# A change to a kernel

A Trainium2 kernel in raw Bass. Each change is traced through the code before it is run; then its result is given, and at the end why.

## The inputs

From the reference program:

~~~python
D_MODEL = 1024
BATCH = 1
SEQ = 128
DEPTH = 2
DEC_BATCH = 1
DEC_SEQ = 128
PAST_LEN = 128
GRID_W = 64
D_RWKV = 512
RWKV_HEAD = 64
N_RWKV_HEADS = D_RWKV // RWKV_HEAD
LORA_W = 64
LORA_A = 64
LORA_G = 128
RWKV_COLS = (D_RWKV, D_RWKV, D_RWKV, LORA_W, LORA_W, LORA_A, LORA_A, LORA_G)
D_RWKV_PROJ = 3 * D_RWKV + 2 * LORA_W + 2 * LORA_A + LORA_G
DECAY_SCALE = math.exp(-0.5)
GN_EPS = 64e-5
D_HYENA = 512
HYENA_ORDER = 2
HYENA_EMB = 33
HYENA_BANDS = (HYENA_EMB - 1) // 2
HYENA_HIDDEN = 64
HYENA_SHORT = 3
HYENA_FAST_DECAY = 0.3
HYENA_SLOW_DECAY = 1.5
HYENA_TARGET = 1e-2
D_HYENA_PROJ = (HYENA_ORDER + 1) * D_HYENA
N_BRANCH = 2
D_IN_PROJ = D_RWKV_PROJ + D_HYENA_PROJ + N_BRANCH * D_MODEL
D_FF = 2816
N_EXPERTS = 8
TOP_K = 2
D_FF_EXPERT = 1408
N_DENSE = (DEPTH + 1) // 2
N_MOE = DEPTH // 2
N_MOD = 6
DEEPNORM_ALPHA = (2 * DEPTH) ** 0.25
DEEPNORM_BETA = (8 * DEPTH) ** -0.25
LN_EPS = 1e-5
POS_BASE = 10000.0
N_KEYS = 48
~~~

The reference program's inputs, by name, type and shape:

~~~text
x_prompt: float32 [1, 128, 1024]
x_sample: float32 [1, 128, 1024]
c: float32 [1, 1024]
state_wkv: float32 [1, 2, 2, 8, 64, 64]
c_ctx: float32 [1024]
w_ada: float32 [2, 1024, 6144]
b_ada: float32 [2, 6144]
w_in: float32 [2, 1024, 5504]
rwkv_mu: float32 [2, 2, 1920]
rwkv_w0: float32 [2, 2, 512]
rwkv_w2: float32 [2, 2, 64, 512]
rwkv_a0: float32 [2, 2, 512]
rwkv_a2: float32 [2, 2, 64, 512]
rwkv_g2: float32 [2, 128, 512]
rwkv_k_k: float32 [2, 512]
rwkv_k_a: float32 [2, 512]
rwkv_r_k: float32 [2, 8, 64]
rwkv_gn_w: float32 [2, 512]
rwkv_gn_b: float32 [2, 512]
hy_conv_w: float32 [2, 3, 1536]
hy_conv_b: float32 [2, 1536]
hy_f1: float32 [2, 33, 64]
hy_fb1: float32 [2, 64]
hy_f2: float32 [2, 64, 64]
hy_fb2: float32 [2, 64]
hy_f3: float32 [2, 64, 2048]
hy_skip: float32 [2, 2, 512]
w_pa: float32 [2, 512, 1024]
w_pb: float32 [2, 512, 1024]
w_o: float32 [2, 1024, 1024]
ln_g: float32 [2, 2, 1024]
ln_b: float32 [2, 2, 1024]
ffn_w_in: float32 [1, 1024, 5632]
ffn_w_out: float32 [1, 2816, 1024]
router_w: float32 [1, 1024, 8]
router_b: float32 [1, 8]
exp_w_in: float32 [1, 8, 1024, 2816]
exp_w_out: float32 [1, 8, 1408, 1024]
~~~

## The kernel

This version passes the check below. Parts that the changes do not touch are left out, as marked.

~~~python
import math
from contextlib import ExitStack
import numpy as np
import concourse.bass as bass
from concourse import mybir
F32 = mybir.dt.float32
F32R = mybir.dt.float32r
U8 = mybir.dt.uint8
ALU = mybir.AluOpType
ACT = mybir.ActivationFunctionType
AX = mybir.AxisListType
P = 128
D = 1024
KB = D // P
T = 128
G = 2
TOK = G * T
LAYERS = 2
DR = 512
NH, HD = 8, 64
RB = 15
# ... lines 22 to 25 left out
GN_EPS = 64e-5
LN_EPS = 1e-5
ALPHA = (2 * LAYERS) ** 0.25
D_FF = 2816
FF_E = 1408
NE = 8
EMB, HID = 33, 64
# ... lines 33 to 38 stand in the diff
NREF = 2
OUTPUT = REFINE + 1 + 2 * NREF
STEPS = OUTPUT + 2
CLOCK_OF = [0, 2, 3] + list(range(5, STEPS + 2))
HALF = (CLOCK_OF[-1] + 1) // 2
FILL_TO = 19
# ... lines 45 to 50 left out
def shape_constants():
# ... lines 52 to 89 left out
    return {"c_ident": f4(np.eye(P)), "c_tri": f4(tri), "c_dft": f4(dft), "c_masks": f4(masks), "c_level": f4(level),
# ... lines 91 to 103 stand in the diff
            items += [("ht", *turned, 0), ("ht", *turned, 1), ("ht_done", *turned)]
        return items + [("affine", l, w)]
    sched += [("ht", 0, 0, 0), ("ht", 0, 0, 1), ("ht_done", 0, 0)]
# ... lines 107 to 130 stand in the diff
                    continue
                sched.append(("scan", l, b, CLOCK_OF.index(clock - b * HALF)))
                slot += 1
                sched += [item for due, item in pending if due <= slot]
# ... lines 135 to 151 stand in the diff
        sched += [("barrier",), ("sine", l, 0), ("gn", l, 0), rest[0][0], ("sine", l, 1), rest[0][1], ("gn", l, 1),
# ... lines 153 to 163 left out
        sched += norm(l, 1, (l + 1, 0) if l + 1 < LAYERS else None)
# ... lines 165 to 171 stand in the diff
        elif what == "merge":
# ... lines 173 to 176 left out
            tiles += [("gate", *a), ("up", *a)]
# ... lines 178 to 180 left out
def in_blocks(i):
    if i < 7:
        return [2 * i, 2 * i + 1]
    if i == 7:
        return [14]
    return [RB + 2 * (i - 8), RB + 2 * (i - 8) + 1]
class Steps:
    def __init__(self, engine, own):
        self.engine, self.own, self.count, self.also = engine, own, 0, []
# ... lines 190 to 192 left out
    def wait_for(self, other, value):
        self.also.append((other, value))
    def wait(self):
        if self.count:
            self.engine.wait_ge(self.own, self.count)
        for other, value in self.also:
            self.engine.wait_ge(other, value)
        self.also = []
def build(nc, A, y_prompt, y_sample, new_state):
    ctx = ExitStack()
    with ctx:
        cursor = [16512]
        def sb(name, shape, dt=F32, at=None):
            size = int(np.prod(shape[1:])) * (1 if dt == U8 else 4)
            size = (size + 31) // 32 * 32
            if at is None:
                at = cursor[0]
                cursor[0] += size
            return nc.alloc_sbuf_tensor_at(name, shape, dt, offset=at)
# ... lines 212 to 219 left out
        IDENT = sb("IDENT", [P, P])
# ... lines 221 to 235 left out
        BADT = sb("BADT", [P, LAYERS, 48])
# ... lines 237 to 245 stand in the diff
        F2 = sb("F2", [HID, HID])
# ... lines 247 to 262 left out
        RW = at(0, "RW", [P, RB, TOK])
        SGW = at(3840, "SGW", [P, 4, DR])
        VT = at(5888, "VT", [P, G, DR])
        KK = at(6912, "KK", [P, 4, TOK])
        YT = at(6912, "YT", [P, 4, TOK])
# ... lines 268 to 298 left out
        TMP = at(19968, "TMP", [P, 4, TOK])
        TMP2 = at(22016, "TMP2", [P, 4, TOK])
        TMP3 = at(18944, "TMP3", [P, 4, TOK])
        YAH = at(22016, "YAH", [P, 4, TOK], F32R)
        YAL = at(23040, "YAL", [P, 4, TOK], F32R)
        BONUS = at(4096, "BONUS", [P, 4, TOK])
        GATE = at(23040, "GATE", [P, 4, TOK])
# ... lines 306 to 313 left out
        HDT = at(24832, "HDT", [HID, 2, T])
# ... lines 315 to 339 left out
        PS = ctx.enter_context(nc.psum_tensor("PS", [P, 8, 512], F32))
        sched, tiles = schedule()
        NT = len(tiles)
        number = {t: n for n, t in enumerate(tiles)}
        def opening(tile):
            return tile[0] == "ada"
# ... lines 346 to 350 left out
        tile_done = sem("tile_done")
# ... lines 352 to 371 left out
        def tile_source(n):
# ... lines 373 to 383 left out
            elif kind in ("gate", "up"):
                half = D_FF if l % 2 == 0 else FF_E
                c = (kind == "up") * half + i * 256
                src = (A["ffn_w_in"][l // 2] if l % 2 == 0 else A["exp_w_in"][l // 2, e])[:, c:c + w]
# ... lines 388 to 405 stand in the diff
            return read_no[max(n for n, t in enumerate(tiles) if t[0] == "gate" and t[1] == l)]
        def dve_reads_through(l):
            return read_no[max(n for n, t in enumerate(tiles) if t[0] == "up" and t[1] == l)]
# ... lines 409 to 412 left out
        dve_read = sem("dve_read")
        barriers, seen = {}, 0
        for at_, item in enumerate(sched):
            barriers[at_] = seen
            seen += item[0] == "barrier"
        first_of = {}
        for at_, item in enumerate(sched):
# ... lines 420 to 425 left out
        def ev(name):
            if name not in E:
                E[name] = sem(name)
            return E[name]
# ... lines 430 to 462 left out
        def _(pool):
# ... lines 464 to 488 left out
            def keys_of(l, b):
# ... lines 490 to 511 left out
                pool.tensor_scalar(BKE[x][:, :, :], BK[x][:, :, 0, :], EX[x][:, 0, end:end + 1], None, ALU.mult)\
                    .then_inc(ev(f"ends{x}"), 1)
            def stage_wait(item):
# ... lines 515 to 523 stand in the diff
# ... lines 524 to 528 left out
                pool.tensor_tensor(YT[:, :, :], YT[:, :, :], GATE[:, :, :], ALU.mult).then_inc(ev("ya"), 1)
            for l in range(LAYERS):
                if l == 0:
                    layer_params(l)
                if l > 0:
# ... lines 534 to 540 stand in the diff
# ... lines 541 to 543 left out
                stage_wait(("scan", l, 7, STEPS - 1))
# ... lines 545 to 559 left out
        def _(pe):
            mm = pe.matmul
            def ready(n):
                if split(n):
                    pe.wait_ge(hi_ready, 4 * split_no[n] + 4)
                    pe.wait_ge(lo_ready, 4 * split_no[n] + 4)
                else:
                    pe.wait_ge(ring_in[n % RING], 16 * (n // RING + 1))
            def bank_free(n):
                old = last_in_bank[n]
# ... lines 570 to 575 stand in the diff
                k, w = tile_width(n)
                h, s = tile_view(WH, split_no[n] % 2, n), tile_view(WL, split_no[n] % 2, n)
                work = [(b, kb) for b in range(w // P) for kb in range(k)]
                for b, kb in work[len(work) * part // parts:len(work) * (part + 1) // parts]:
# ... lines 580 to 582 left out
                    mm(out, h[:, kb, c], lo[:, kb, :], start=False, stop=False)
                    last = mm(out, s[:, kb, c], hi[:, kb, :], start=False, stop=kb == k - 1)
                if part == parts - 1:
                    last.then_inc(tile_done, 1)
            def cond():
                pe.wait_ge(cond_in, NCOND)
                pe.transpose(PS[:, 2, 0:16], COND[:, :], IDENT[0:16, 0:16]).then_inc(ev("start_ps"), 1)
                pe.wait_ge(ev("cond_silu"), 1)
            def bias():
# ... lines 592 to 596 left out
            def consts():
                pe.wait_ge(const_in, NCONST)
                pe.wait_ge(ev("ones_set"), 1)
# ... lines 600 to 623 stand in the diff
# ... lines 624 to 627 left out
                for kb in range(KB):
                    last = pe.transpose(PS[:, 2 + 2 * g + kb // 4, (kb % 4) * P:(kb % 4 + 1) * P],
                                        X[:, g, kb * P:(kb + 1) * P], IDENT[:, :])
# ... lines 631 to 644 stand in the diff
                        mm(PS[:, 2 + 2 * d + g, :], WLOW[q, g * T:(g + 1) * T], W2[q, :], start=True, stop=False, skip_group_check=True)
                        for b in range(4):
# ... lines 647 to 657 stand in the diff
                    for b in range(4):
                        o = (d * 4 + b) * HD
# ... lines 660 to 666 stand in the diff
                bk = [2 + 3 * x, 3 + 3 * x, 4 + 3 * x]
                four = lambda bank, s: PS[:, bank, s * T:(s + 1) * T]
                half = lambda bank, s: PS[:, bank, s * HD:(s + 1) * HD]
# ... lines 670 to 766 left out
            def head_sums(src, which, bank):
                for b in range(4):
                    last = mm(PS[:, bank + b // 2, (b % 2) * TOK:(b % 2 + 1) * TOK], HEAD[:, which, :], src[:, b, :],
                              start=True, stop=True)
# ... lines 771 to 788 stand in the diff
# ... lines 789 to 791 left out
            def filt(l, part):
                if part in (0, 1):
                    if part == 0:
# ... lines 795 to 801 stand in the diff
                else:
                    o = part - 2
# ... lines 804 to 810 stand in the diff
# ... lines 811 to 959 left out
        def _(act):
            steps = Steps(act, sem("act_steps"))
            fn = act.activation
            def make_hi(n):
# ... lines 964 to 967 left out
                if m >= 2:
                    prev = next(q for q in range(n - 1, -1, -1) if split(q) and split_no[q] == m - 2)
                    act.wait_ge(tile_done, prev + 1)
# ... lines 971 to 978 stand in the diff
                    prev = next(o for o in range(n - 1, -1, -1) if split(o) and split_no[o] == m - 2)
                    act.wait_ge(tile_done, prev + 1)
                c = slice(q * TILE // 4, (q + 1) * TILE // 4)
                fn(WH[:, m % 2, c], WRING[:, n % RING, c], ACT.Copy).then_inc(hi_ready, 1)
            def cond():
                act.dma_start(COND[0:8, :], A["c_ctx"].rearrange("(k p) -> k p", p=P)).then_inc(cond_in, 16)
                act.dma_start(COND[8:16, :], A["c"][0].rearrange("(k p) -> k p", p=P)).then_inc(cond_in, 16)
                act.dma_start(IDENT[:, :], A["c_ident"]).then_inc(cond_in, 16)
# ... lines 987 to 992 left out
# ... lines 993 to 1008 stand in the diff
# ... lines 1009 to 1011 left out
                for kb in range(4):
                    steps(fn(HTF[:, kb, t], PS[:, 2 + 2 * g, kb * P:(kb + 1) * P], ACT.Identity,
                             bias=MODT[:, l, shift + kb, g:g + 1], scale=MODT[:, l, scale + kb, g:g + 1]))
                steps.wait()
                fn(HTH[:, 0:4, t], HTF[:, 0:4, t], ACT.Copy).then_inc(ev("ht_hi"), 1)
                steps.wait_for(ev("ht_hi"), 2 * (2 * l + w) + g + 1)
                if l == 1 and w == 1 and g == 1:
                    fn(RWH[:, :, :], RW_[:, :, :], ACT.Copy).then_inc(ev("router_hi"), 1)
# ... lines 1020 to 1023 left out
            def mixed(l, i):
                make_hi(number["in", l, i, 0] + 2)
                mix(l, i)
            def mix(l, i):
                n = number["in", l, i, 0]
                act.wait_ge(tile_done, n + 1)
                for x, b in enumerate(in_blocks(i)):
                    src = PS[:, bank_of[n], x * TOK:(x + 1) * TOK]
                    if b < RB:
                        last = fn(RW[:, b, :], src, ACT.Identity, scale=CEN[:, b:b + 1])
                    elif b < RB + HB:
                        c = b - RB
                        last = fn(HY[:, c, :], src, ACT.Identity, scale=PT[:, ROW_AT["cw1"] + c:ROW_AT["cw1"] + c + 1],
                                  bias=PT[:, ROW_AT["cb"] + c:ROW_AT["cb"] + c + 1])
                    else:
                        last = fn(SG[:, b - RB - HB, :], src, ACT.Sigmoid)
                if i < 14:
                    last.then_inc(ev("center"), 1)
                    steps.wait_for(ev("center"), l * 14 + i + 1)
                else:
# ... lines 1044 to 1064 stand in the diff
                i, blk, d = l * 8 + b, b // 2, b % 2
# ... lines 1066 to 1068 left out
                if step == 0:
# ... lines 1070 to 1074 left out
                    fn(AA[x][:, :], PS[:, bk[1], 0:TOK], ACT.Tanh, bias=A0H[:, c:c + 1], scale=0.5).then_inc(ev(f"rate{x}"), 1)
# ... lines 1076 to 1082 left out
                elif FIRST_LEVEL <= step < REFINE - 1:
                    lv = step - FIRST_LEVEL
                    act.wait_ge(ev(f"update{x}"), j * LEVELS + lv + 1)
                    fn(FM[x][:, :, :], four(bk[0]), ACT.Copy).then_inc(ev(f"level{x}"), 1)
# ... lines 1087 to 1090 left out
                elif step == OUTPUT + 1:
# ... lines 1092 to 1095 left out
                    act.dma_start(new_state[0, l, d, 2 * blk:2 * blk + 2].rearrange("h v k -> v h k"), SFS[x][:, :, :])\
# ... lines 1097 to 1109 stand in the diff
            def filt(l, part):
                if part >= 2:
                    o = part - 2
                    first, third = ((4, 6), (2, 7))[o]
                    act.wait_ge(ev("spec_ps"), 2 * l + o + 1)
# ... lines 1115 to 1121 stand in the diff
                    act.wait_ge(ev("zT_ps"), 2 * (2 * l + o) + g + 1)
                    own = bank_of[number["in", l, 21, 0]]
                    bank = own if o and g else 1 - own
                    fn(ZT[:, g, :], PS[:, bank, :], ACT.Copy).then_inc(ev("zT"), 1)
# ... lines 1126 to 1204 left out
        def _(dve):
            steps = Steps(dve, sem("dve_steps"))
            tt, ts, stt = dve.tensor_tensor, dve.tensor_scalar, dve.scalar_tensor_tensor
            def param(name, b):
                return PT[:, ROW_AT[name] + b:ROW_AT[name] + b + 1]
            def make_lo(n):
# ... lines 1211 to 1213 left out
                k, w = tile_width(n)
# ... lines 1215 to 1232 stand in the diff
                for x in range(LAYERS):
# ... lines 1234 to 1238 left out
            def consts():
# ... lines 1240 to 1245 left out
            def params(l):
# ... lines 1247 to 1252 left out
                steps(ts(KAM[:, :], PT[:, ROW_AT["ka"]:ROW_AT["ka"] + 4], -0.5, 1.0, ALU.mult, ALU.add))
# ... lines 1254 to 1268 stand in the diff
                dve.wait_ge(ev("xT"), (2 * l + w) * 4 + 2 * g + 2)
# ... lines 1270 to 1277 left out
                tt(HTL[:, :, t], HTF[:, :, t], HTH[:, :, t].bitcast(F32), ALU.subtract).then_inc(ev("ht_lo"), 1)
                steps.wait_for(ev("ht_lo"), 2 * (2 * l + w) + g + 1)
                if l == 1 and w == 1 and g == 1:
                    dve.wait_ge(ev("router_hi"), 1)
                    tt(RWL[:, :, :], RW_[:, :, :], RWH[:, :, :].bitcast(F32), ALU.subtract).then_inc(ev("router_lo"), 1)
# ... lines 1283 to 1285 left out
                steps.wait()
            def mixed(l, i):
                make_lo(number["in", l, i, 0] + 2)
                mix(l, i)
            def mix(l, i):
                n = number["in", l, i, 0]
# ... lines 1292 to 1306 stand in the diff
                            steps(last)
                    if side == 0:
                        steps.wait()
            def keys(l):
                steps.wait()
# ... lines 1312 to 1323 stand in the diff
            def wprep(l):
                steps.wait()
                dve.sem_inc(ev("glow"), 1)
# ... lines 1327 to 1334 stand in the diff
                bk = [2 + 3 * x, 3 + 3 * x, 4 + 3 * x]
                q4 = lambda m: m.rearrange("p (a t) -> p a t", a=1).broadcast_to([P, 4, T])
                flat = lambda t_: t_.rearrange("p a n -> p (a n)")
                def off_block(lv):
                    dve.wait_ge(ev(f"turned{x}"), j * LEVELS + lv + 1)
# ... lines 1340 to 1406 left out
                elif step == OUTPUT:
                    dve.wait_ge(ev(f"y_ps{x}"), j + 1)
                    src = PS[:, bk[0], 0:TOK]
                    if d == 0:
                        dve.tensor_copy(YT[:, blk, :], src).then_inc(ev(f"y_added{x}"), 1)
                    else:
                        dve.wait_ge(ev("y_added0"), j + 1)
                        tt(YT[:, blk, :], YT[:, blk, :], src, ALU.add).then_inc(ev(f"y_added{x}"), 1)
                    if b >= 6:
                        dve.wait_ge(ev(f"y_added{x}"), j + 1)
            def gn(l, part):
                two = lambda x: x.rearrange("p (a b) t -> p a (b t)", a=2)
# ... lines 1419 to 1444 stand in the diff
                x, k_ = HDT[:, 0, :], HDT[:, 1, :]
# ... lines 1446 to 1657 left out
                    {"mix": mix, "split": split_tile, "bias": bias, "consts": consts, "params": params, "col": col, "keys": keys, "key_norms": key_norms,
                     "values": values, "ht": ht, "ht_done": ht_done, "wprep": wprep, "scan": scan,
                     "gn": gn, "sine": sine, "filter": filt, "conv": conv, "merge": merge, "gates": gates,
                     "resid": resid, "affine": affine, "router": router,
                     "pair": pair, "down": down}[what](*a)
# ... lines 1663 to 1676 left out
~~~

## The check

Each version is built for the chip and then run in the instruction-level simulator with its race detector on. The run must end, and the outputs must be finite and agree with the reference within bounds. A version can fail by a data race, a semaphore race, a deadlock, NaN or inf, wrong values, a read of memory that it has not written, or a refusal by the build. The simulator fills memory that was never written with NaN and refuses most reads of bytes that still belong to an earlier tile.

## Change 1, to the kernel above

~~~diff
--- before.py
+++ after.py
@@ -33,6 +33,7 @@
 RING = 3
 ADA = 6 * D // 256
 ADA_HEAD = 2 * D // 256
+ADA_GROUPS = [(0, 0, ADA_HEAD), (0, ADA_HEAD, ADA), (1, 0, ADA_HEAD), (1, ADA_HEAD, ADA)]
 TILE = 2048
 LEVELS = 7
 FIRST_LEVEL, REFINE = 4, 4 + LEVELS
@@ -91,13 +92,17 @@
             "c_feats": f4(feats.T), "c_window": f4(np.stack([window, window_b], 1)), "c_pos": f4(pos),
             "c_head": f4(np.stack([head, head / HD], 1)),
             "c_rank": f4(np.broadcast_to(NE - np.arange(NE), (P, NE)))}
+def group_of(l, j):
+    return next(g for g, (m, first, end) in enumerate(ADA_GROUPS) if m == l and first <= j < end)
+def group_tiles(g):
+    l, first, end = ADA_GROUPS[g]
+    return [(l, j) for j in range(first, end)]
 def schedule():
     sched = [("cond",)]
     for j in range(ADA_HEAD):
-        sched.append(("ada", 0, j, 0, 2))
-        sched += [("turn", 0, j - 1), ("col", 0, j - 1)] if j else [("bias",)]
-        sched += [("ada", 0, j, 1, 2), ("row", 0, j)]
-    sched += [("turn", 0, ADA_HEAD - 1), ("col", 0, ADA_HEAD - 1), ("consts",), ("params", 0), ("barrier",)]
+        sched.append(("ada", 0, j))
+        sched += [("row", 0, j)] if j else [("row", 0, j), ("bias",)]
+    sched += [("line", 0), ("consts",), ("turn", 0), ("params", 0), ("col", 0), ("barrier",)]
     def norm(l, w, turned):
         items = [("gates", l, w), ("resid", l, w, 0), ("z", l, w, 0), ("resid", l, w, 1), ("z", l, w, 1)]
         if turned:
@@ -107,24 +112,27 @@
     for l in range(LAYERS):
         sched += [("in", l, i) for i in range(5)] + [("keys", l), ("in", l, 5), ("key_norms", l), ("in", l, 6)]
         sched += [("values", l), ("in", l, 7), ("wprep", l), ("barrier",)]
-        order, fill, pieces, needs = [], [], 8, {}
-        behind = [(l, j) for j in range(ADA_HEAD, ADA)] + [(l + 1, j) for j in range(ADA_HEAD) if l + 1 < LAYERS]
+        fill, pieces = [], 8
+        behind = [(m, j) for g in ((1, 2), (3,))[l] for m, j in group_tiles(g)]
+        gaps = ([2] * 10 + [4], [2, 1, 2, 1, 2, 1, 2, 1, 2, 1, 1])[l]
         for i in range(8, FILL_TO):
-            order.append(("in", l, i))
-            order += [("ada", m, j) for m, j in behind[len(behind) * (i - 8) // (FILL_TO - 8):len(behind) * (i - 7) // (FILL_TO - 8)]]
-        ahead = order[2:] + [("in", l, FILL_TO), ("in", l, FILL_TO + 1)]
-        for tile, second in zip(order, ahead):
-            kind, m, i = tile
-            if kind == "in":
-                fill += [(("part", m, i, p, pieces), []) for p in range(pieces)]
-                after = [(1, ("mix", m, i))]
-            else:
-                fill += [(("ada", m, i, p, 2), []) for p in range(2)]
-                after = [(1, ("line", m, i)), (3, ("turn", m, i)), (5, ("col", m, i))]
-            after += [(2 + q, ("split", tile, q)) for q in range(4) if second[0] == "in"]
-            fill[-1] = (fill[-1][0], after)
-            needs["part" if second[0] == "in" else "ada", second[1], second[2]] = [item for delay, item in after]
-        slots, slot, used, pending, split_due = 8 * STEPS, 0, 0, [], 0
+            after = {p: [] for p in range(pieces)}
+            after[7].append((1, ("mix", l, i)))
+            if i + 1 < FILL_TO:
+                for q in range(4):
+                    after[4 + q].append((1, ("split", l, i + 1, q)))
+            fill += [(("part", l, i, p, pieces), after[p]) for p in range(pieces)]
+            for m, j in [behind.pop(0) for _ in range(gaps[i - 8])]:
+                g = group_of(m, j)
+                ends = [(1, ("line", g)), (4, ("turn", g)), (7, ("col", g))] if j + 1 == ADA_GROUPS[g][2] else []
+                fill.append((("ada", m, j), ends))
+        fill[-1][1].extend((2 + q, ("split", l, FILL_TO + q // 4, q % 4)) for q in range(8))
+        slots, slot, used, pending = 8 * STEPS, 0, 0, []
+        def needed(piece, item):
+            if piece[0] == "part":
+                return piece[3] == 0 and item[0] == "split"
+            g = group_of(piece[1], piece[2])
+            return item[0] in ("line", "turn", "col") and item[1] < g
         for clock in range(HALF * 9):
             for b in range(8):
                 if clock - b * HALF not in CLOCK_OF:
@@ -135,17 +143,11 @@
                 pending = [(due, item) for due, item in pending if due > slot]
                 while slot * len(fill) // slots > used:
                     piece, after = fill[used]
-                    if piece[3] == 0:
-                        early = [item for due, item in pending if item in needs.get(piece[:3], [])]
-                        sched += early
-                        pending = [entry for entry in pending if entry[1] not in early]
+                    early = [item for due, item in pending if needed(piece, item)]
+                    sched += early
+                    pending = [entry for entry in pending if entry[1] not in early]
                     sched.append(piece)
-                    for delay, item in after:
-                        due = slot + delay
-                        if item[0] == "split":
-                            due = split_due = max(due, split_due)
-                        pending.append((due, item))
-                    pending.sort(key=lambda entry: entry[0])
+                    pending = sorted(pending + [(slot + delay, item) for delay, item in after], key=lambda entry: entry[0])
                     used += 1
         sched += [item for due, item in pending]
         rest = [[("part", l, i, 0, 1), ("later", l, i)] for i in range(FILL_TO, 22)]
@@ -165,7 +167,7 @@
     sched.append(("barrier",))
     tiles = []
     for what, *a in sched:
-        if what == "in" or what in ("ada", "part") and a[2] == 0:
+        if what in ("in", "ada") or what == "part" and a[2] == 0:
             tiles.append(("ada" if what == "ada" else "in", a[0], a[1], 0))
         elif what == "conv" and a[1] == 0:
             tiles.append(("in", a[0], 21, 0))
@@ -237,9 +239,9 @@
         LNT = sb("LNT", [P, LAYERS, 4 * KB])
         FOLD = sb("FOLD", [P, KB, 2])
         MODT = sb("MODT", [P, LAYERS, 48, 2])
-        CONDP = sb("CONDP", [P, KB, 32])
-        SEL = sb("SEL", [P, 2])
-        ADAR = sb("ADAR", [P, 2, 256])
+        CONDP = sb("CONDP", [P, KB, 62])
+        SEL = sb("SEL", [P, 32])
+        ADAR = sb("ADAR", [P, 256])
         A2 = sb("A2", [P, DR])
         G2 = sb("G2", [P, DR])
         F1 = sb("F1", [EMB, HID])
@@ -388,18 +390,31 @@
             else:
                 src = (A["ffn_w_out"][l // 2] if l % 2 == 0 else A["exp_w_out"][l // 2, e])[i * 256:i * 256 + k * P, :]
             return src.rearrange("(k p) w -> p k w", p=P)
+        def in_scan(kind, i):
+            return kind == "in" and 8 <= i < FILL_TO
         reader = []
         for kind, l, i, e in tiles:
-            reader.append({"ada": "dve", "in": "act" if i >= 14 else "dve", "gate": "act", "up": "dve"}.get(kind))
+            ends = kind == "ada" and i + 1 == ADA_GROUPS[group_of(l, i)][2]
+            reader.append({"ada": "dve" if ends else None, "in": "act" if i >= 14 else "dve", "gate": "act", "up": "dve"}.get(kind))
         read_no = [sum(r == reader[n] for r in reader[:n + 1]) for n in range(NT)]
         bank_of, last_in_bank = [None] * NT, [None] * NT
         u, held = 0, {}
         for n, (kind, l, i, e) in enumerate(tiles):
-            if reader[n]:
+            if kind == "ada":
+                bank_of[n] = 1
+                last_in_bank[n] = held.get(1) if i == ADA_GROUPS[group_of(l, i)][1] else None
+            elif in_scan(kind, i):
+                bank_of[n] = 0
+                last_in_bank[n] = held.get(0)
+            elif reader[n]:
                 bank_of[n] = u % 2
                 last_in_bank[n] = held.get(u % 2)
-                held[u % 2] = n
                 u += 1
+            if reader[n]:
+                held[bank_of[n]] = n
+        def group_end(g):
+            l, first, end = ADA_GROUPS[g]
+            return number["ada", l, end - 1, 0]
         pairs = [t[1:] for t in tiles if t[0] == "gate"]
         pair_no = {t: u for u, t in enumerate(pairs)}
         def act_reads_through(l):
@@ -515,9 +530,9 @@
                 pool.wait_ge(act_stage, barrier_after(item))
                 pool.wait_ge(dve_stage, barrier_after(item))
             def gating(l):
-                pool.wait_ge(ev("gn_rstd"), l + 1)
-                pool.wait_ge(ev("bonus_read"), l + 1)
-                pool.wait_ge(ev("gate_copied"), l + 1)
+                pool.wait_ge(ev("gn_dve"), 5 * l + 5)
+                pool.wait_ge(ev("gn_dve"), 5 * l + 4)
+                pool.wait_ge(ev("gn_act"), 3 * l + 2)
                 steps(pool.tensor_tensor(YT[:, :, :], YT[:, :, :], TMP2[:, :, :], ALU.mult))
                 steps.wait()
                 for b in range(4):
@@ -534,7 +549,7 @@
                     pool.wait_ge(tile_done, max(n for n, t in enumerate(tiles) if t[:2] == ("down", l - 1)) + 1)
                 pool.dma_start(S0R[:, :, :, :], A["state_wkv"][0, l].rearrange("d h v k -> v d h k"))\
                     .then_inc(s0_in, 16)
-                pool.wait_ge(ev("kk_done"), l + 1)
+                pool.wait_ge(ev("kk_dve"), 3 * l + 3)
                 for x in range(2):
                     pool.memset(S0P[x][:, :, :], 0.0).then_inc(ev("zeros"), 1)
                 for x in range(2):
@@ -570,6 +585,7 @@
                 if old is not None:
                     pe.wait_ge(act_read if reader[old] == "act" else dve_read, read_no[old])
             def product(n, hi, lo, part=0, parts=1):
+                kind, l, i, e = tiles[n]
                 if part == 0:
                     ready(n)
                     bank_free(n)
@@ -600,24 +616,26 @@
             def params(l):
                 pe.wait_ge(param_in, NPARAM * (l + 1))
                 pe.transpose(PS[:, 3, 0:NROW], PROW[:, :], IDENT[0:NROW, 0:NROW]).then_inc(ev("paramT"), 1)
-            def ada(l, j, part, parts):
+            def ada(l, j):
                 n = number["ada", l, j, 0]
-                if part == 0:
-                    ready(n)
+                ready(n)
+                m, first, end = ADA_GROUPS[group_of(l, j)]
+                if j == first:
                     bank_free(n)
                 w = tile_view(WRING, n % RING, n)
-                for kb in range(KB * part // parts, KB * (part + 1) // parts):
+                at_ = 30 - 2 * (j - first)
+                for kb in range(KB):
                     strip = slice(32 * (kb % 4), 32 * (kb % 4) + 32)
-                    last = mm(PS[strip, bank_of[n], 0:256], CONDP[:, kb, :], w[:, kb, :], start=kb < 4, stop=kb >= 4)
-                if part == parts - 1:
-                    last.then_inc(tile_done, 1)
-            def turn(l, j):
-                n = number["ada", l, j, 0]
-                pe.wait_ge(ev("ada_row"), l * ADA + j + 1)
-                if l == 0 and j == 0:
+                    last = mm(PS[strip, bank_of[n], 0:256], CONDP[:, kb, at_:at_ + 32], w[:, kb, :],
+                              start=j == first and kb < 4, stop=j + 1 == end and kb >= 4, skip_group_check=True)
+                last.then_inc(tile_done, 1)
+            def turn(g):
+                n = group_end(g)
+                pe.wait_ge(ev("ada_row"), g + 1)
+                if g == 0:
                     pe.wait_ge(ev("sel_set"), 1)
                 for b in range(2):
-                    last = mm(PS[:, bank_of[n], 256 + 2 * b:258 + 2 * b], ADAR[:, j % 2, b * P:(b + 1) * P], SEL[:, :],
+                    last = mm(PS[:, bank_of[n], 256 + 32 * b:288 + 32 * b], ADAR[:, b * P:(b + 1) * P], SEL[:, :],
                               start=True, stop=True)
                 last.then_inc(ev("ada_turn"), 1)
             def ht(l, w, g):
@@ -631,14 +649,14 @@
                     if kb % 4 == 3:
                         last.then_inc(ev("xT"), 1)
             def key_norms(l):
-                pe.wait_ge(ev("kk_sq"), l + 1)
+                pe.wait_ge(ev("kk_dve"), 3 * l + 1)
                 for b in range(4):
                     last = mm(PS[:, 2 + b // 2, (b % 2) * TOK:(b % 2 + 1) * TOK], HEAD[:, 0, :], TMP[:, b, :],
                               start=True, stop=True)
                 last.then_inc(ev("kk_norm"), 1)
             def wprep(l):
                 pe.wait_ge(ev("wlow"), l + 1)
-                pe.wait_ge(ev("kk_max"), l + 1)
+                pe.wait_ge(ev("kk_dve"), 3 * l + 2)
                 for d in range(2):
                     for g in range(G):
                         q = slice(HD * d, HD * d + HD)
@@ -647,11 +665,11 @@
                             w0 = ROW_AT["w0"] + d * 4 + b
                             last = mm(PS[:, 2 + 2 * d + g, b * P:(b + 1) * P], PT[:, w0:w0 + 1].broadcast_to([P, P]),
                                       IDENT[:, :], start=False, stop=True, skip_group_check=True)
-                        last.then_inc(ev("w_pre"), 1)
+                        last.then_inc(ev("wprep_ps"), 1)
                 for g in range(G):
                     for b in range(4):
                         last = pe.transpose(PS[:, 6 + g, b * P:(b + 1) * P], RW[:, 8 + b, g * T:(g + 1) * T], IDENT[:, :])
-                    last.then_inc(ev("vT"), 1)
+                    last.then_inc(ev("wprep_ps"), 1)
                 pe.wait_ge(s0_in, 16 * (l + 1))
                 pe.wait_ge(ev("sgw"), 4 * l + 3)
                 for d in range(2):
@@ -660,7 +678,7 @@
                         last = pe.transpose(PS[:, 4, o:o + HD],
                                             S0R[:, d, 2 * b:2 * b + 2, :].rearrange("v h k -> v (h k)"),
                                             IDENT[0:HD, 0:HD])
-                last.then_inc(ev("s0T"), 1)
+                last.then_inc(ev("wprep_ps"), 1)
             def scan(l, b, step):
                 i, blk, d = l * 8 + b, b // 2, b % 2
                 j, x = l * 4 + blk, d
@@ -771,18 +789,18 @@
                 return last
             def gn(l, part):
                 if part == 0:
-                    head_sums(YT, 1, 2).then_inc(ev("gn_mean"), 1)
+                    head_sums(YT, 1, 2).then_inc(ev("gn_ps"), 1)
                     for b in range(4):
                         last = mm(PS[:, 6 + b // 2, (b % 2) * TOK:(b % 2 + 1) * TOK], G2[:, b * P:(b + 1) * P], GLOW,
                                   start=True, stop=True)
-                    last.then_inc(ev("gn_gate"), 1)
+                    last.then_inc(ev("gn_ps"), 1)
                 elif part == 1:
-                    pe.wait_ge(ev("gn_sq"), l + 1)
-                    head_sums(TMP, 1, 2).then_inc(ev("gn_var"), 1)
+                    pe.wait_ge(ev("gn_act"), 3 * l + 1)
+                    head_sums(TMP, 1, 2).then_inc(ev("gn_ps"), 1)
                 elif part == 2:
-                    pe.wait_ge(ev("gate_copied"), l + 1)
-                    pe.wait_ge(ev("rk_prod"), l + 1)
-                    head_sums(TMP3, 0, 6).then_inc(ev("gn_bonus"), 1)
+                    pe.wait_ge(ev("gn_act"), 3 * l + 2)
+                    pe.wait_ge(ev("gn_dve"), 5 * l + 2)
+                    head_sums(TMP3, 0, 6).then_inc(ev("gn_ps"), 1)
             def sine(l, part):
                 if part == 0:
                     mm(PS[0:HID, 4, 0:T], F1[:, :], FEATS[:, :], start=True, stop=True).then_inc(ev("sines_ps"), 1)
@@ -795,7 +813,7 @@
                         pe.wait_ge(f3_in, 32 * (l + 1))
                         pe.wait_ge(ev("sines_done"), 2 * l + 2)
                     else:
-                        pe.wait_ge(ev("gn_eps"), l + 1)
+                        pe.wait_ge(ev("gn_dve"), 5 * l + 3)
                     for q in range(2):
                         last = mm(PS[:, (4 if part == 0 else 2) + q, :], HD1[:, 1, :], F3[:, 2 * part + q, :], start=True, stop=True)
                     last.then_inc(ev("filt_ps"), 1)
@@ -804,7 +822,7 @@
                     first, third = ((4, 6), (2, 7))[o]
                     pe.wait_ge(ev("filt"), 2 * l + o + 1)
                     if o == 0:
-                        pe.wait_ge(ev("bonus_read"), l + 1)
+                        pe.wait_ge(ev("gn_dve"), 5 * l + 4)
                     mm(PS[:, first, :], DFT[:, 0, :], HS[:, 2 * o, :], start=True, stop=True)
                     mm(PS[:, first + 1, :], DFT[:, 1, :], HS[:, 2 * o, :], start=True, stop=True)
                     mm(PS[:, third, :], DFT[:, 2, :], HS[:, 2 * o + 1, :], start=True, stop=True)\
@@ -971,8 +989,8 @@
                 k, w = tile_width(n)
                 for c in (slice(0, k * w // 2), slice(k * w // 2, k * w)):
                     fn(WH[:, m % 2, c], WRING[:, n % RING, c], ACT.Copy).then_inc(hi_ready, 2)
-            def split_tile(tile, q):
-                n = number[(*tile, 0)] + 2
+            def split_tile(l, i, q):
+                n = number["in", l, i, 0]
                 m = split_no[n]
                 if q == 0:
                     act.wait_ge(ring_in[n % RING], 16 * (n // RING + 1))
@@ -993,16 +1011,15 @@
                 act.dma_start(X[:, 1, :], A["x_sample"][0]).then_inc(x_in, 16)
                 act.wait_ge(ev("start_ps"), 1)
                 act.wait_ge(ev("cond_zeros"), 1)
-                fn(CONDP[:, :, 0:2], PS[:, 2, 0:16].rearrange("p (g k) -> p k g", g=G), ACT.Silu).then_inc(ev("cond_silu"), 1)
+                fn(CONDP[:, :, 30:32], PS[:, 2, 0:16].rearrange("p (g k) -> p k g", g=G), ACT.Silu).then_inc(ev("cond_silu"), 1)
             def row(l, j):
                 make_hi(number["ada", l, j, 0] + 2)
-                line(l, j)
-            def line(l, j):
-                n = number["ada", l, j, 0]
+            def line(g):
+                n = group_end(g)
                 act.wait_ge(tile_done, n + 1)
-                if l * ADA + j >= 2:
-                    act.wait_ge(ev("ada_turn"), l * ADA + j - 1)
-                fn(ADAR[:, j % 2, :], PS[:, bank_of[n], 0:256], ACT.Copy).then_inc(ev("ada_row"), 1)
+                if g:
+                    act.wait_ge(ev("ada_turn"), g)
+                fn(ADAR[:, :], PS[:, bank_of[n], 0:256], ACT.Copy).then_inc(ev("ada_row"), 1)
             def mod_columns(l, w):
                 return 3 * w * 8, (3 * w + 1) * 8
             def ht(l, w, g):
@@ -1044,21 +1061,21 @@
                     last.then_inc(act_read, 1)
                     steps.wait_for(act_read, read_no[n])
             def key_norms(l):
-                act.wait_ge(ev("kk_max"), l + 1)
+                act.wait_ge(ev("kk_dve"), 3 * l + 2)
                 fn(TMP2[:, :, :], TMP2[:, :, :], ACT.Sqrt).then_inc(ev("kk_root"), 1)
                 steps.wait_for(ev("kk_root"), l + 1)
             def wprep(l):
                 act.wait_ge(ev("values"), l + 1)
                 fn(WLOW, WLOW, ACT.Tanh).then_inc(ev("wlow"), 1)
                 for x in range(4):
-                    act.wait_ge(ev("w_pre"), l * 4 + x + 1)
+                    act.wait_ge(ev("wprep_ps"), l * 7 + x + 1)
                     fn(SGW[:, x, :], PS[:, 2 + x, :], ACT.Sigmoid).then_inc(ev("sgw"), 1)
                 for g in range(G):
-                    act.wait_ge(ev("vT"), l * 2 + g + 1)
+                    act.wait_ge(ev("wprep_ps"), l * 7 + 5 + g)
                     steps(fn(VT[:, g, :], PS[:, 6 + g, :], ACT.Copy))
                 act.wait_ge(ev("glow"), l + 1)
                 steps(fn(GLOW, GLOW, ACT.Sigmoid))
-                act.wait_ge(ev("s0T"), l + 1)
+                act.wait_ge(ev("wprep_ps"), l * 7 + 7)
                 steps(fn(S0T[:, :, :], PS[:, 4, :].rearrange("p (a b) -> p a b", a=8), ACT.Copy))
                 act.wait_ge(ev("sgw"), 4 * (l + 1))
             def scan(l, b, step):
@@ -1097,13 +1114,13 @@
                         .then_inc(ev(f"state_out{x}"), 16)
             def gn(l, part):
                 if part == 0:
-                    act.wait_ge(ev("gn_cent"), l + 1)
-                    fn(TMP[:, :, :], YT[:, :, :], ACT.Square).then_inc(ev("gn_sq"), 1)
-                    act.wait_ge(ev("gn_gate"), l + 1)
-                    fn(GATE[:, :, :].rearrange("p (a b) t -> p a (b t)", a=2), PS[:, 6:8, :], ACT.Copy).then_inc(ev("gate_copied"), 1)
+                    act.wait_ge(ev("gn_dve"), 5 * l + 1)
+                    fn(TMP[:, :, :], YT[:, :, :], ACT.Square).then_inc(ev("gn_act"), 1)
+                    act.wait_ge(ev("gn_ps"), 4 * l + 2)
+                    fn(GATE[:, :, :].rearrange("p (a b) t -> p a (b t)", a=2), PS[:, 6:8, :], ACT.Copy).then_inc(ev("gn_act"), 1)
                 elif part == 1:
-                    act.wait_ge(ev("gn_eps"), l + 1)
-                    fn(TMP2[:, :, :], TMP2[:, :, :], ACT.Sqrt).then_inc(ev("gn_root"), 1)
+                    act.wait_ge(ev("gn_dve"), 5 * l + 3)
+                    fn(TMP2[:, :, :], TMP2[:, :, :], ACT.Sqrt).then_inc(ev("gn_act"), 1)
             def sine(l, part):
                 act.wait_ge(ev("sines_arg"), 2 * l + part + 1)
                 fn(HD1[:, part, :], HDT[:, 0, :], ACT.Sin).then_inc(ev("sines_done"), 1)
@@ -1115,7 +1132,7 @@
                     fn(KF[:, o, 0:2, :], PS[:, first:first + 2, :], ACT.Copy).then_inc(ev("kf"), 1)
                     fn(KF[:, o, 2, :], PS[:, third, :], ACT.Copy).then_inc(ev("kf"), 1)
             def first_turn(l):
-                act.wait_ge(ev("gn_bonus"), l + 1)
+                act.wait_ge(ev("gn_ps"), 4 * l + 4)
                 copy_z(l, 0)
             def copy_z(l, o):
                 for g in range(G):
@@ -1215,18 +1232,18 @@
                 for x, c in enumerate((slice(0, k * w // 2), slice(k * w // 2, k * w))):
                     dve.wait_ge(hi_ready, 4 * m + 2 * x + 2)
                     tt(WL[:, m % 2, c], WRING[:, n % RING, c], WH[:, m % 2, c].bitcast(F32), ALU.subtract).then_inc(lo_ready, 2)
-            def split_tile(tile, q):
-                n = number[(*tile, 0)] + 2
+            def split_tile(l, i, q):
+                n = number["in", l, i, 0]
                 m = split_no[n]
                 dve.wait_ge(hi_ready, 4 * m + q + 1)
                 c = slice(q * TILE // 4, (q + 1) * TILE // 4)
                 tt(WL[:, m % 2, c], WRING[:, n % RING, c], WH[:, m % 2, c].bitcast(F32), ALU.subtract).then_inc(lo_ready, 1)
             def bias():
                 dve.wait_ge(cond_in, NCOND)
-                steps(tt(SEL[:, :], IDENT[:, 0:2], IDENT[:, 32:34], ALU.add))
+                steps(tt(SEL[:, :], IDENT[:, 0:32], IDENT[:, 32:64], ALU.add))
                 for c in (64, 96):
                     steps.wait()
-                    steps(tt(SEL[:, :], SEL[:, :], IDENT[:, c:c + 2], ALU.add))
+                    steps(tt(SEL[:, :], SEL[:, :], IDENT[:, c:c + 32], ALU.add))
                 steps.wait()
                 dve.sem_inc(ev("sel_set"), 1)
                 dve.wait_ge(ev("start_ps"), 2)
@@ -1254,15 +1271,21 @@
                 steps(ts(A0H[:, :], PT[:, ROW_AT["a0"]:ROW_AT["a0"] + 8], 0.5, None, ALU.mult))
                 steps.wait()
                 steps(ts(CEN[:, :], CEN[:, :], -1.0, 1.0, ALU.mult, ALU.add))
-            def col(l, j):
-                n = number["ada", l, j, 0]
-                dve.wait_ge(ev("ada_turn"), l * ADA + j + 1)
-                c = slice(2 * j, 2 * j + 2)
-                bias = BADT[:, l, c].rearrange("p (b a) -> p b a", a=1).broadcast_to([P, 2, 2])
-                if j == 0:
-                    steps.wait()
-                tt(MODT[:, l, c, :], PS[:, bank_of[n], 256:260].rearrange("p (b c) -> p b c", c=2), bias, ALU.add)\
-                    .then_inc(dve_read, 1)
+            def col(g):
+                n = group_end(g)
+                l, first, end = ADA_GROUPS[g]
+                dve.wait_ge(ev("ada_turn"), g + 1)
+                if g == 0:
+                    steps.wait()
+                k_ = end - first
+                for b in range(2):
+                    bias = BADT[:, l, 2 * first:2 * end].rearrange("p (t b a) -> p b t a", b=2, a=1)[:, b].broadcast_to([P, k_, 2])
+                    out = MODT[:, l, 2 * first:2 * end, :].rearrange("p (t b) c -> p b t c", b=2)[:, b]
+                    turned = PS[:, bank_of[n], 256 + 32 * b:256 + 32 * b + 2 * k_].rearrange("p (t c) -> p t c", c=2)
+                    last = tt(out, turned, bias, ALU.add)
+                    if b == 0:
+                        steps(last)
+                last.then_inc(dve_read, 1)
                 steps.wait_for(dve_read, read_no[n])
             def ht(l, w, g):
                 shift, scale = 3 * w * KB, (3 * w + 1) * KB
@@ -1292,15 +1315,16 @@
                 if i >= 14:
                     return
                 dve.wait_ge(ev("center"), l * 14 + i + 1)
+                blocks = list(enumerate(in_blocks(i)))
                 for side in range(2):
-                    for x, b in enumerate(in_blocks(i)):
+                    for x, b in blocks:
                         src = PS[:, bank_of[n], x * TOK:(x + 1) * TOK].rearrange("p (g t) -> p g t", g=G)
                         dst = RW[:, b, :] if b < RB else HY[:, b - RB, :]
                         dst = dst.rearrange("p (g t) -> p g t", g=G)
                         o, s = (dst[:, :, 1:T], src[:, :, 0:T - 1]) if side == 0 else (dst[:, :, 0:T - 1], src[:, :, 1:T])
                         c = b + side * (RB + HB)
                         last = stt(o, s, PT[:, c:c + 1], o, ALU.mult, ALU.add)
-                        if side == 1 and x == len(in_blocks(i)) - 1:
+                        if side == 1 and (x, b) == blocks[-1]:
                             last.then_inc(dve_read, 1)
                             steps.wait_for(dve_read, read_no[n])
                         else:
@@ -1312,12 +1336,12 @@
                 for b in range(4):
                     steps(ts(KK[:, b, :], RW[:, 4 + b, :], param("kk", b), None, ALU.mult))
                 steps.wait()
-                tt(TMP[:, :, :], KK[:, :, :], KK[:, :, :], ALU.mult).then_inc(ev("kk_sq"), 1)
+                tt(TMP[:, :, :], KK[:, :, :], KK[:, :, :], ALU.mult).then_inc(ev("kk_dve"), 1)
             def key_norms(l):
                 dve.wait_ge(ev("kk_norm"), l + 1)
                 ts(TMP2[:, :, :].rearrange("p (a b) t -> p a (b t)", a=2), PS[:, 2:4, :], 1e-24, None, ALU.max)\
-                    .then_inc(ev("kk_max"), 1)
-                steps.wait_for(ev("kk_max"), l + 1)
+                    .then_inc(ev("kk_dve"), 1)
+                steps.wait_for(ev("kk_dve"), 3 * l + 2)
             def values(l):
                 steps.wait()
                 dve.sem_inc(ev("values"), 1)
@@ -1327,8 +1351,8 @@
                 dve.wait_ge(ev("kk_root"), l + 1)
                 steps(dve.reciprocal(TMP2[:, :, :], TMP2[:, :, :]))
                 steps.wait()
-                tt(KK[:, :, :], KK[:, :, :], TMP2[:, :, :], ALU.mult).then_inc(ev("kk_done"), 1)
-                steps.wait_for(ev("kk_done"), l + 1)
+                tt(KK[:, :, :], KK[:, :, :], TMP2[:, :, :], ALU.mult).then_inc(ev("kk_dve"), 1)
+                steps.wait_for(ev("kk_dve"), 3 * l + 3)
             def scan(l, b, step):
                 i, blk, d = l * 8 + b, b // 2, b % 2
                 j, x = l * 4 + blk, d
@@ -1419,26 +1443,26 @@
                 if part == 0:
                     for x in range(2):
                         dve.wait_ge(ev(f"state_out{x}"), 16 * 4 * (l + 1))
-                    dve.wait_ge(ev("gn_mean"), l + 1)
-                    tt(two(YT[:, :, :]), two(YT[:, :, :]), PS[:, 2:4, :], ALU.subtract).then_inc(ev("gn_cent"), 1)
+                    dve.wait_ge(ev("gn_ps"), 4 * l + 1)
+                    tt(two(YT[:, :, :]), two(YT[:, :, :]), PS[:, 2:4, :], ALU.subtract).then_inc(ev("gn_dve"), 1)
                     steps(tt(TMP3[:, :, :], RW[:, 0:4, :], KS, ALU.mult))
                     steps.wait()
                     for b in range(4):
                         last = ts(TMP3[:, b, :], TMP3[:, b, :], param("rk", b), 0.5, ALU.mult, ALU.mult)
                         if b < 3:
                             steps(last)
-                    last.then_inc(ev("rk_prod"), 1)
-                    steps.wait_for(ev("rk_prod"), l + 1)
+                    last.then_inc(ev("gn_dve"), 1)
+                    steps.wait_for(ev("gn_dve"), 5 * l + 2)
                 elif part == 1:
-                    dve.wait_ge(ev("gn_var"), l + 1)
-                    ts(two(TMP2[:, :, :]), PS[:, 2:4, :], GN_EPS, None, ALU.add).then_inc(ev("gn_eps"), 1)
+                    dve.wait_ge(ev("gn_ps"), 4 * l + 3)
+                    ts(two(TMP2[:, :, :]), PS[:, 2:4, :], GN_EPS, None, ALU.add).then_inc(ev("gn_dve"), 1)
                 elif part == 2:
-                    dve.wait_ge(ev("gn_bonus"), l + 1)
-                    steps.wait()
-                    tt(two(BONUS[:, :, :]), PS[:, 6:8, :], two(RW[:, 8:12, :]), ALU.mult).then_inc(ev("bonus_read"), 1)
+                    dve.wait_ge(ev("gn_ps"), 4 * l + 4)
+                    steps.wait()
+                    tt(two(BONUS[:, :, :]), PS[:, 6:8, :], two(RW[:, 8:12, :]), ALU.mult).then_inc(ev("gn_dve"), 1)
                 elif part == 3:
-                    dve.wait_ge(ev("gn_root"), l + 1)
-                    dve.reciprocal(TMP2[:, :, :], TMP2[:, :, :]).then_inc(ev("gn_rstd"), 1)
+                    dve.wait_ge(ev("gn_act"), 3 * l + 3)
+                    dve.reciprocal(TMP2[:, :, :], TMP2[:, :, :]).then_inc(ev("gn_dve"), 1)
             def sine_argument(bank, c, mark):
                 big, two_pi = 12582912.0, 2 * math.pi
                 hi_part = 6.28125
~~~

### Trace

1. Hunks in order.
 - Constants: `ADA_GROUPS`, four groups of ada tiles with sizes 8, 16, 8, 16 (ADA = 24, ADA_HEAD = 8).
 - Schedule: `line`, `turn` and `col` run once per group. The opening interleaves only `ada` and `row`, with `bias` once after the first `row`. The scan fill uses `gaps`, splits tile i+1 from parts 4..7 of tile i, and has `needed`.
 - SBUF: CONDP 32 to 62 columns, SEL 2 to 32, ADAR one buffer instead of two.
 - Banks: ada in bank 1, scan "in" tiles in bank 0, others `u % 2`; only a group's end has a reader.
 - Semaphores: `kk_*` merge into `kk_dve` (3 a layer), `w_pre/vT/s0T` into `wprep_ps` (7), `gn_*` into `gn_ps` (4), `gn_act` (3) and `gn_dve` (5).
 - Bodies of `ada`, `turn`, `line`, `col`, `split_tile`, `bias`; a `blocks` list in `mix`.

2. CONDP window. The condition sits in columns 30:32 and `at_ = 30 - 2 * (j - first)`, so tile t lands in rows 2t, 2t+1 of each strip. t=0 reads 30:62, t=7 reads 16:48, t=15 reads 0:32. All are within 62. Are the other columns zero? ACT waits `cond_zeros` before the Silu write; that wait fits a fill overlapping the written columns. The fill line itself is left out. PE reads after `cond_silu`.

3. Accumulation. On the first tile kb 0..3 carry start, one per 32-row strip; kb 4..7 and every later tile carry start=False. The Trainium skill's PSUM page says first_mm clears a bank in the quadrants it writes, so four starts cover all four strips. Does another start hit bank 1 while a group is open? Scan tiles are in bank 0 and `bk` spans banks 2..7. `turn` writes bank 1 only after `ada_row` reaches g+1, which follows the group's last tile. The second start in `turn` clears bits, not data. Layer 0 runs groups 1 and 2 in sequence; the first tile of group 2 calls `bank_free` on the group 1 end, so it waits for `col`. In the opening, `consts` sits between `line` and `turn`; on PE it only waits, while `params` uses bank 3.

4. Fold and columns. SEL sums IDENT[:, 0:32], 32:64, 64:96, 96:128, so SEL[p, c] is 1 where p mod 32 = c. `turn` writes 256:288 and 288:320, within 512. `col` reads 256+32b, 2k_ wide (16 or 32), viewed as (t, c). Its output MODT "(t b) c" has index 2t+b, the old 2j+b, and the bias has the same order. Rows 16..31 for 8-tile groups are products with zeros, hence written. One PSUM input and one SBUF input are legal on VectorE.

5. ADAR is single. `line(g)` waits `ada_turn` >= g, so the previous fold has finished reading. Turn g waits `ada_row` g+1. Closed.

6. Fill counts. STEPS = 18, slots = 144. Layer 0 fill is 88 + 24 = 112 (gaps 10·2+4); layer 1 is 88 + 16 = 104. Both are below 144, so at most one piece goes out per slot.

7. Is `mix` of tile i scheduled before part 0 of tile i+1, now that both use bank 0 and `needed` ignores mix? Mix is due one slot after part 7, and due items are emitted before pieces. At least one ada lies between, so part 0 comes two slots or more later. No circular wait there.

8. `dve_read` counting: values follow tile order, so DVE must run reads in that order. Group 0 end is 1, in 0..7 are 2..9, in 8..13 are 10..15. Group 1 ends after in 15, giving 16; group 2 ends after in 18, giving 17. Tiles 14 and up are read by ACT, so a `col` seven slots late passes no DVE mix. Group 3 also ends after in 18. In order.

9. Bank handover. Layer 0: in 0..7 alternate to u=7, so held[1] is in 7 when group 1 opens; in 19 (u=8) is bank 0 after in 18, in 20 is bank 1 after group 2's `col`, in 21 bank 0. Layer 1 starts at u = 11 + 22 = 33; in 7 is bank 0, in 6 is held[1] for group 3; in 19 is bank 1 and waits for `col(3)`. That `col` is in `sched += [item for due, item in pending]`, before the rest. `copy_z` takes its bank from `bank_of`, so parity change there is followed. Gate bank parity in layer 0 flips against the old version; the pair code is not printed.

10. Splits. Tile i+1 uses the other WH/WL buffer; ACT waits `tile_done` of the split tile two before, i-1, already finished by part 4 of i. Part 0 pulls pending splits early, and PE also waits `hi_ready` and `lo_ready`. The last entry's eight splits give in 19 and 20, whose predecessors 17 and 18 are done.

11. Ring slot. In layer 0 in 9 is number n8+3, thus the same slot as in 8. Could ACT's `ring_in` wait at split q=0 block the scan while in 8's parts 5..7 remain? If the refill waits on in 8's `lo_ready`, the slot is free early, since `product` reads WH and WL, never WRING. If it waited on `tile_done`, PE scan steps between the parts would need ACT, and the wait would be circular. The refill lines are left out, so this is a risk and no finding.

12. `kk_dve`: keys 3l+1, key_norms 3l+2, wprep 3l+3. Each next increment follows a PE or ACT answer (`kk_norm`, `kk_root`) to the previous one. PE, ACT and Pool values 1, 2, 2, 3 match.

13. `wprep_ps`: four at x = 2d+g, two transposes, one state: 7. ACT waits 7l+x+1, 7l+5+g, 7l+7. The tensor-engine page states MATMULs complete in program order, so one count serves.

14. `gn_ps`: mean 1, gate 2, var 3, bonus 4, all from PE parts 0, 1, 2. `gn_act`: square 1, gate copy 2, root 3. `gn_dve`: centre 1, rk 2, eps 3, bonus 4, reciprocal 5. The PSUM page calls the ScalarE and VectorE queues strict FIFO, so each count has a single ordered source. Pool waits 5, 4 and gn_act 2; `filt` waits 3 and 4; PE part 2 waits gn_act 2 and gn_dve 2. All agree provided parts run in numerical order, as visible for 0 and 1; the lines placing parts 2 and 3 are left out.

15. Space: CONDP +960 bytes, SEL +96 (8 padded to 32, now 128), ADAR -1024; net +32. The total cannot be formed.

16. Argument shapes: `split` passes (l, i, q), `ada` two, `line/turn/col` one; each new body accepts these. The `tiles` test takes `in`/`ada` and part 0. The `blocks` list gives the same final pair as before.

17. Weighing: no printed line yields a failure. The riskiest new access is the long open group in bank 1, closed by `last_in_bank[n] = held.get(1) if i == ADA_GROUPS[group_of(l, i)][1] else None` with `bank_free`. The early `ring_in` wait is the main remaining doubt, as a hang. Forecast: it should pass.

Verdict before the run: it passes the check (chance of passing: 76 in 100).

### Result

The version passed the check. It also gave the right result on a Trainium2 chip.

## Why change 1 passed

A near version failed with a data race:

~~~text
PsumBankConflict: PSUM bank conflict (core 0): Activation READ(PS) and the earlier PE WRITE(PS) both use PSUM bank 0, partitions 0-31, and nothing orders them: the earlier instruction is PE instruction #564 and engine Activation is only synchronized with PE instructions through #558.
Prior Instruction I-1714 :  PE Matmult out=[dt.float32@PS_set+256:[[4096, 128], [1, 256]]] in=[dt.float32r@HTH_50_set+256:[[2048, 128], [1, 256]], dt.float32r@WL_90_set+384:[[4096, 128], [1, 128]]] start_tensor_calc=False stop_tensor_calc=False tile_size=(128, 128) tile_position=(0, 0) 
[cut]
~~~

From that version to this one (the hunks that bear on the fault; 4 others are left out):

~~~diff
--- before.py
+++ after.py
@@ -118,6 +118,5 @@
         for i in range(8, FILL_TO):
             after = {p: [] for p in range(pieces)}
-            after[3].append((1, ("mix", l, i, 0)))
-            after[7].append((1, ("mix", l, i, 1)))
+            after[7].append((1, ("mix", l, i)))
             if i + 1 < FILL_TO:
                 for q in range(4):
@@ -590,13 +587,6 @@
             def product(n, hi, lo, part=0, parts=1):
                 kind, l, i, e = tiles[n]
-                before = tiles[last_in_bank[n]] if last_in_bank[n] is not None else ("", 0, 0, 0)
-                halves = in_scan(kind, i) and in_scan(before[0], before[2])
                 if part == 0:
                     ready(n)
-                    if halves:
-                        pe.wait_ge(ev("half_read"), half_no(before[1], before[2]))
-                    else:
-                        bank_free(n)
-                elif halves and part == parts // 2:
                     bank_free(n)
                 k, w = tile_width(n)
@@ -611,6 +601,4 @@
                 if part == parts - 1:
                     last.then_inc(tile_done, 1)
-                elif in_scan(kind, i) and part == parts // 2 - 1:
-                    last.then_inc(ev("half_done"), 1)
             def cond():
                 pe.wait_ge(cond_in, NCOND)
@@ -1054,13 +1042,8 @@
                 make_hi(number["in", l, i, 0] + 2)
                 mix(l, i)
-            def mix(l, i, half=None):
+            def mix(l, i):
                 n = number["in", l, i, 0]
-                if half == 0:
-                    act.wait_ge(ev("half_done"), half_no(l, i))
-                else:
-                    act.wait_ge(tile_done, n + 1)
+                act.wait_ge(tile_done, n + 1)
                 for x, b in enumerate(in_blocks(i)):
-                    if half is not None and x != half:
-                        continue
                     src = PS[:, bank_of[n], x * TOK:(x + 1) * TOK]
                     if b < RB:
~~~

Change 1 puts every scan input tile in bank 0, so consecutive tiles no longer alternate banks. The easiest break is a ScalarE or VectorE read of that bank while PE is still writing it.

Three waits keep PE and its readers apart. ACT's `mix` starts with `act.wait_ge(tile_done, n + 1)`, which `product` raises only on its last part. DVE follows through `center`. PE opens the next tile with `bank_free(n)` at `part == 0`, which waits for `act_read` or `dve_read` of the tile that held the bank.

The near version let ACT start after `half_done`, raised at `part == parts // 2 - 1`, while PE went on to the second half of the same bank. The message fits: the PE write is at `PS_set+256`, the second block's columns, and ACT is synchronized only through #558, not #564. The pair is likely half 0 of `mix` against the second half of the same tile; the message names no source line.

The rule is in the message and in the Trainium skill's PSUM page, which agree: two engines collide by bank and quadrant, so disjoint columns do not help. The near version on a chip: not run.

The trace in hindsight. The forecast was right. Step 7 puts `mix` ahead of the next tile's part 0, and step 9 follows which tile last held each bank. Neither names the bank 0 conflict or `act.wait_ge(tile_done, n + 1)`; step 17 ranked the bank 1 group as riskiest instead.

The recounts agree: 144 slots, 112 and 104 pieces, u = 33 at layer 1, and net +32 bytes.

The pass settles step 11's doubt about an early `ring_in` wait: no hang followed. Steps 2, 9, 11 and 14 partly rested on left-out lines: the zero fill, the pair code, the refill, and where parts 2 and 3 of `gn` are placed.

To carry over. When a change gives successive matmul tiles one PSUM bank, check that each reader waits for the tile's last matmul and that the next tile's first matmul waits for the last read. A wait for half of the bank's columns does not separate the engines.
